# A change to a kernel

A Trainium2 kernel in raw Bass. Each change is traced through the code before it is run; then its result is given, and at the end why.

## The inputs

From the reference program:

~~~python
D_MODEL = 1024
BATCH = 1
SEQ = 512
DEPTH = 1
CHUNK = 64
D_MIX = D_MODEL
LRU_WIDTH = D_MIX // 4
LRU_HEADS = 4
LRU_HEAD_DIM = LRU_WIDTH // LRU_HEADS
CONV_WIDTH = 4
LRU_C = 8.0
FOX_WIDTH = D_MIX // 2
FOX_HEAD_DIM = 64
FOX_HEADS = FOX_WIDTH // FOX_HEAD_DIM
Q_BLOCK = 128
RWKV_WIDTH = D_MIX - LRU_WIDTH - FOX_WIDTH
RWKV_HEAD_DIM = 64
RWKV_HEADS = RWKV_WIDTH // RWKV_HEAD_DIM
DECAY_RANK = 32
AAA_RANK = 32
GATE_RANK = 64
N_GROUPS = 4
EXPERTS_PER_GROUP = 4
N_EXPERTS = N_GROUPS * EXPERTS_PER_GROUP
TOP_K = 2
D_EXPERT = 256
NORM_EPS = 1e-6
GN_EPS = 64e-5
LRU_COLS = 2 * LRU_WIDTH
FOX_COLS = 3 * FOX_WIDTH + FOX_HEADS
RWKV_COLS = 3 * RWKV_WIDTH + DECAY_RANK + AAA_RANK + GATE_RANK
D_IN = LRU_COLS + FOX_COLS + RWKV_COLS
DEPTH_2 = 2
CHUNK_2 = 128
RET_HEADS = 4
RET_QK_DIM = 128
RET_V_DIM = 256
RET_QK_WIDTH = RET_HEADS * RET_QK_DIM
RET_V_WIDTH = RET_HEADS * RET_V_DIM
GMLP_GROUPS = 4
GMLP_WIDTH = D_MODEL
GMLP_GROUP_DIM = GMLP_WIDTH // GMLP_GROUPS
def setup_inputs(seed=0):
    out = dict(first_inputs(seed))
    for name, value in second_inputs(seed + 1).items():
        if name != "x":
            out[name + "_2"] = value
    return out
def setup_inputs(seed=0):
    import zlib
    import numpy as np
    out = dict(_drawn_inputs(seed))
    spreads = {}
    factors = {'lru_ba': 8.0,
     'lru_bx': 8.0,
     'lru_norm_g': 3.165,
     'fox_qnorm_g': 3.039,
     'fox_knorm_g': 4.147,
     'fox_norm_g': 3.015,
     'rwkv_w2': 8.0,
     'rwkv_a0': 3.407,
     'rwkv_kk': 4.609,
     'rwkv_ka': 3.477,
     'rwkv_ln_g': 5.893,
     'rwkv_ln_b': 8.0,
     'norm2_g': 3.059,
     'router_gb': 3.899,
     'router_eb': 5.293,
     'b_ada_2': 3.19,
     'norm1_2': 8.0,
     'norm2_2': 6.185,
     'bs_gmlp_2': 4.513,
     'vnorm_gmlp_2': 28.388,
     'b_pool_2': 51.645,
     'pool_scale_2': 3.768,
     'final_norm_2': 7.975}
    for name, (base, spread) in spreads.items():
        noise = np.random.default_rng([zlib.crc32(name.encode()), seed]).standard_normal(out[name].shape)
        drawn = base * np.exp(spread * noise) if base else spread * noise
        out[name] = __import__('jax').numpy.asarray(drawn.astype(out[name].dtype))
    for name, factor in factors.items():
        out[name] = (out[name] * factor).astype(out[name].dtype)
    return out
~~~

## The kernel

This version passes the check below. Parts that the changes do not touch are left out, as marked.

~~~python
from contextlib import ExitStack, contextmanager
import concourse.bass as bass
import numpy as np
from concourse import mybir
F32 = mybir.dt.float32
F32R = mybir.dt.float32r
I32 = mybir.dt.int32
ALU = mybir.AluOpType
ACT = mybir.ActivationFunctionType
AX = mybir.AxisListType
P = 128
TOK = 512
TB = TOK // P
D = 1024
KT = D // P
SLAB_COLS = 256
SLAB = KT * SLAB_COLS
EPS = 1e-6
GN_EPS = 64e-5
IN1_PAIRS, OUT1_PAIRS = 6, 2
GROUPS, PER_GROUP = 4, 4
# ... lines 22 to 25 left out
W_COLS = GROUPS * PER_GROUP + 1
# ... lines 27 to 33 left out
FF_GROUPS = 4
# ... lines 35 to 40 left out
CH = 64
# ... lines 42 to 53 left out
V1, V1_COLS = _places([
# ... lines 55 to 78 left out
        self.eng, self.done, self.n, self.own = eng, done, 0, 0
    def again(self, eng):
        self.eng = eng
        return self
    def __call__(self, ins, sem=None, value=None):
# ... lines 84 to 98 left out
def build(nc, t):
    with ExitStack() as whole:
        def sb(name, shape, dt=F32, ctx=whole):
            return ctx.enter_context(nc.sbuf_tensor("sb_" + name, shape, dt))
        def over(name, base, skip, shape, dt=F32):
            return nc.alloc_sbuf_tensor_at("sb_" + name, shape, dt, offset=nc.lookup_mloc(base).addr + 4 * skip)
        def sem(name):
            return whole.enter_context(nc.semaphore(name))
# ... lines 107 to 111 left out
        w_hi = [sb(f"w_hi{j}", [P, SLAB], F32R) for j in range(2)]
        w_lo = [sb(f"w_lo{j}", [P, SLAB], F32R) for j in range(2)]
        T = sb("T", [P, 4, TOK])
        ident = sb("ident", [P, P])
        ones = sb("ones", [P, P])
        vec = sb("vec", [P, 512])
        mod = vec[:, V1_COLS:V1_COLS + ADA_COLS]
        pd = [whole.enter_context(nc.psum_tensor(f"pd{i}", [P, TOK], F32)) for i in range(4)]
# ... lines 120 to 123 left out
        slab_done = [sem(f"slab_done{j}") for j in range(2)]
# ... lines 125 to 137 left out
        ahead_hi, ahead_lo, ahead_out = sem("ahead_hi"), sem("ahead_lo"), sem("ahead_out")
        shift_ready, shift_done, shift_kept, shift_turned = (sem(n) for n in (
# ... lines 140 to 145 stand in the diff
            eng.sem_inc(loops_begun, 1)
            return eng.Fori(first, count)
        def split(act, m, j):
            act.wait_ge(raw_loaded[j], 16 * m + 16)
            if not isinstance(m, int) or m > 0:
                act.wait_ge(slab_done[j], m)
            act.copy(w_hi[j][:], raw[j][:]).then_inc(w_hi_ready[j], 1)
        def split_next(act, m, j):
            split(act, m + j, 1 - j)
        def remainder(pool, m, j):
            pool.wait_ge(w_hi_ready[j], m + 1)
            pool.tensor_tensor(w_lo[j][:], raw[j][:], w_hi[j][:].bitcast(F32),
                               ALU.subtract).then_inc(w_lo_ready[j], 1)
        FRONT = (slice(0, SLAB // 2), slice(SLAB // 2, SLAB))
        def split_front(act, m, e):
            act.wait_ge(raw_loaded[0], 16 * m + 16)
            act.copy(w_hi[0][:, FRONT[0]], raw[0][:, FRONT[0]]).then_inc(front_hi, 1)
            act.copy(w_hi[0][:, FRONT[1]], raw[0][:, FRONT[1]]).then_inc(w_hi_ready[0], 1)
# ... lines 164 to 175 left out
        def slab_starts(pe, m, j):
            pe.wait_ge(w_lo_ready[j], m + 1)
            if not isinstance(m, int) or m > 0:
                pe.wait_ge(slab_out[j], m)
        def slab_rows(pe, m, j, hi, lo, ready=None):
            slab_starts(pe, m, j)
            for k in range(KT):
                if ready is not None:
                    pe.wait_ge(ready[0], ready[1] + k + 1)
                slab_piece(pe, j, k, hi, lo)
        def slab_piece(pe, j, k, hi, lo, at=None):
            for f in range(2):
                cols = slice(k * SLAB_COLS + f * P, k * SLAB_COLS + f * P + P)
# ... lines 189 to 198 left out
        def token_piece(pe, j, b, hi, lo):
            out = pd[2 * j + b // 2][:, (b % 2) * SLAB_COLS:(b % 2 + 1) * SLAB_COLS]
            toks = slice(b * P, (b + 1) * P)
            for k in range(KT):
                cols = slice(k * SLAB_COLS, (k + 1) * SLAB_COLS)
# ... lines 204 to 253 left out
        def slabs_to_x(pe, m, hi, lo, ready, u, sq, added, raised=None):
# ... lines 255 to 257 left out
            for f in range(2):
                for k in range(KT):
                    cols = slice(k * SLAB_COLS + f * P, k * SLAB_COLS + f * P + P)
# ... lines 261 to 391 left out
        def norm_vector(dve, v, u, sq, gain, shift=None, m=None):
# ... lines 393 to 396 left out
        def norm_scaled(dve, u, sq, gain, shift=None, v=None, m=None):
# ... lines 398 to 416 left out
        H = over("H", h_hi, 0, [P, 2 * KT, TOK])
# ... lines 418 to 422 left out
        Y = sb("Y", [P, KT, TOK])
        stage = ExitStack()
        M = sb("M", [P, 36, TOK], ctx=stage)
# ... lines 426 to 428 left out
        small = sb("small", [P, 88], ctx=stage)
# ... lines 430 to 442 left out
        S_old, W_sb, U_sb = Y[:, 0, 0:256], Y[:, 0, 256:512], Y[:, 1, 0:256]
        S_bd = (Y[:, 1, 256:512], Y[:, 2, 0:256])
        d_end = small[:, 0:16].rearrange("p (a b) -> p a b", a=2)
        lru_x, lru_g, lb_sum = M[:, 0:2], M[:, 14:16], M[:, 30:32]
        gelu = lru_g
        xc, li, la = Y[:, 6:8], M[:, 18:20], M[:, 16:18]
# ... lines 449 to 461 stand in the diff
            return H[:, h]
        def kz(h):
            return xT[:, 4 + h // 2] if h % 2 == 0 else W[:, 12 + h // 2]
        def spare_row(h):
            return slice(64, 65) if h % 2 == 0 else slice(0, 1)
# ... lines 467 to 476 left out
        def stage_sem(name):
            stage_sems.append(nc.alloc_semaphore(name=name))
            return stage_sems[-1]
        c_loaded = stage_sem("c_loaded")
        squares_added = stage_sem("squares_added")
# ... lines 482 to 484 left out
        kk_raw, kk_sq, kk_sum, kk_root = stage_sem("kk_raw"), stage_sem("kk_sq"), stage_sem("kk_sum"), stage_sem("kk_root")
        kk_max, kk_log = stage_sem("kk_max"), stage_sem("kk_log")
        bonus_in, bonus_sum, cum_ready, prev_ready = (stage_sem(n) for n in (
            "bonus_in", "bonus_sum", "cum_ready", "prev_ready"))
        decays, scaled = stage_sem("decays"), stage_sem("scaled")
        tr_done, tr_out = stage_sem("tr_done"), stage_sem("tr_out")
        gram_done, gram_out, x0_out, x0_ready = (stage_sem(n) for n in (
            "gram_done", "gram_out", "x0_out", "x0_ready"))
        ct_ready, ct_x, ct_x_out, x_ct_x, x_next = (stage_sem(n) for n in (
            "ct_ready", "ct_x", "ct_x_out", "x_ct_x", "x_next"))
        seq_w, seq_w_out, seq_u, seq_u_out, seq_s, seq_s_out, seq_o, seq_o_out = (stage_sem(n) for n in (
            "seq_w", "seq_w_out", "seq_u", "seq_u_out", "seq_s", "seq_s_out", "seq_o", "seq_o_out"))
        ln_mean, ln_cen, ln_sq, ln_var, ln_root, y_rwkv = (stage_sem(n) for n in (
            "ln_mean", "ln_cen", "ln_sq", "ln_var", "ln_root", "y_rwkv"))
        lru_xc, lru_gates, lru_acts, lru_sqrt_in, lru_b, lru_val, lru_sq, lru_sum, lru_root, y_lru = (
            stage_sem(n) for n in ("lru_xc", "lru_gates", "lru_acts", "lru_sqrt_in", "lru_b", "lru_val",
                             "lru_sq", "lru_sum", "lru_root", "y_lru"))
        lru_gelu = stage_sem("lru_gelu")
        qk_log, qk_scale = stage_sem("qk_log"), stage_sem("qk_scale")
        qk_sq, qk_sum, qk_ready, fl_soft, negc_ready = (stage_sem(n) for n in (
# ... lines 505 to 518 stand in the diff
        sums_out, lru_spread, ln_spread = (stage_sem(n) for n in ("sums_out", "lru_spread", "ln_spread"))
# ... lines 520 to 528 stand in the diff
        seq_wu, seq_so = px[0], px[2]
        mixers = ExitStack()
        block = mixers.enter_context(nc.Block())
        @block.sync
        def _(sp):
            for n in range(4):
                sp.dma_start(xT[:, 2 * n:2 * n + 2], t["x"][:, 2 * n:2 * n + 2]).then_inc(x_loaded[n], 16)
            sp.dma_start(ones[:], t["ones"]).then_inc(vec_loaded, 16)
            sp.dma_start(ident[:], t["ident"]).then_inc(vec_loaded, 16)
            sp.dma_start(vec[:, 0:V1_COLS], t["vec1"]).then_inc(vec_loaded, 16)
# ... lines 539 to 572 left out
        def _(pool):
            pool.memset(fl[:], 0.0).then_inc(fl_in, 1)
# ... lines 575 to 578 left out
            pool.wait_ge(slab_done[1], IN1_PAIRS)
            pool.memset(H[64:128, 0:8:2], 0.0).then_inc(qz_zero, 1)
            pool.wait_ge(qz_zero, 1)
            pool.memset(H[64:65, 0:8:2], 1.0).then_inc(qz_ones, 1)
            pool.memset(H[0:64, 1:8:2], 0.0).then_inc(qz_zero, 1)
# ... lines 584 to 590 stand in the diff
            pe.wait_ge(squares_added, 4)
            token_sums(pe, M[:, 0], True, True).then_inc(norm_sum, 1)
            spread_inverse(pe, 0)
            slab_rows(pe, 0, 0, h_hi, h_lo, (h_ready, 0))
            def pieces(m, j, first, count):
# ... lines 596 to 820 left out
            def seq_means():
                pe.wait_ge(seq_s_out, NCH + 1)
                pe.wait_ge(seq_o_out, NCH)
                for j in range(2):
                    pe.matmul((seq_wu, seq_so)[j][:], blk[:], OT[:, j], start=True, stop=True).then_inc(ln_mean, 1)
# ... lines 826 to 833 left out
            def lru_sums(j):
                pe.wait_ge(lru_sq, j + 1)
                for b in range(TB):
                    last = pe.matmul(seq_wu[:, b:b + 1], lru_sqr[:, j, b * P:(b + 1) * P], ones[:, 0:1],
                                     start=False, stop=(j == 1 and b == TB - 1), skip_group_check=True)
                if j == 1:
                    last.then_inc(lru_sum, 1)
            def spread_lru():
                pe.wait_ge(sums_out, 2)
                pe.wait_ge(ln_cen, 2)
                for b in range(TB):
                    last = pe.matmul(seq_so[:, b * P:(b + 1) * P], small[:, 64 + b:65 + b].to_broadcast([P, P]),
                                     ident[:], start=True, stop=True)
                last.then_inc(lru_spread, 1)
            def spread_ln(j):
                if j == 1:
                    pe.wait_ge(y_lru, 2)
# ... lines 851 to 856 left out
            def scores(n):
                h, qb = UNITS[n]
                if n >= 2:
                    pe.wait_ge(sc_exp, n - 1)
                keys = (qb + 1) * P
                out = pd[n % 2]
                if n == 0:
                    pe.wait_ge(slab_out[1], IN1_PAIRS)
# ... lines 865 to 869 left out
                pe.matmul(out[:, 0:keys], qz(h)[:, qb * P:(qb + 1) * P], kz(h)[:, 0:keys],
                          start=True, stop=False)
# ... lines 872 to 878 stand in the diff
                    pe.wait_ge(sc_tr_out, n - 1)
                for b in range(qb + 1):
# ... lines 881 to 900 stand in the diff
                    scores(n)
                if c < NCH:
# ... lines 903 to 905 left out
                if 2 <= n < len(UNITS) + 2:
                    turn(n - 2)
# ... lines 908 to 915 stand in the diff
                    seq_means()
                if n in (11, 12):
                    ln_sums(n - 11)
                if n in (15, 16):
                    lru_sums(n - 15)
                if n == 24:
# ... lines 922 to 934 stand in the diff
            act.preload_act_table(ACT.Sqrt)
            for n in range(4):
                act.wait_ge(x_loaded[n], 16)
                norm_squares(act, M[:, 0:8], [n])
            split(act, 0, 0)
            norm_scalar(act, 0, M[:, 0:8], first=4)
# ... lines 941 to 943 left out
            def store(m, j, dst):
                act.wait_ge(slab_done[j], m + 1)
# ... lines 946 to 950 left out
            act.wait_ge(slab_done[0], 1)
            act.copy(A[:, 6], pd[0][:])
            act.wait_ge(fl_in, 1)
            act.activation(fl[0:8], pd[1][0:8], ACT.Identity,
                           bias=v1("fox_fb", rows=slice(0, 8))).then_inc(slab_out[0], 1)
# ... lines 956 to 1033 left out
            def inverse_root(p):
# ... lines 1035 to 1037 left out
                act.activation(qk_rstd[:, p % 2], sum_bank[p % 2][:], ACT.Ln, bias=EPS,
                               scale=1.0 / 64).then_inc(qk_log, 1)
                act.wait_ge(qk_log, p + 1)
                act.activation(qk_rstd[:, p % 2], qk_rstd[:, p % 2], ACT.Exp, scale=-0.5).then_inc(qk_scale, 1)
            for n in range(TB * INVERSE_LEVELS):
# ... lines 1043 to 1052 left out
                if n == 1:
# ... lines 1054 to 1059 left out
                    for j in range(2):
                        a(act.activation(soft[:, j:j + 1], small[:, 20 + j:21 + j], ACT.Identity,
                                         bias=small[:, 22 + j:23 + j]))
# ... lines 1063 to 1076 left out
            def gate(n):
                dst, bias = ((lr, "lru_ba"), (li, "lru_bx"))[n // 2]
# ... lines 1079 to 1085 left out
            def lb_root(j):
                act.wait_ge(lru_sqrt_in, j + 1)
                act.activation(lb[:, j], lb[:, j], ACT.Sqrt, scale=2.0).then_inc(lru_b, 1)
            def decay(j):
                act.wait_ge(lru_acts, 2)
                act.activation(la[:, j], lr[:, j], ACT.Exp, scale=small[:, 18 + j:19 + j])
                act.activation(lb[:, j], lr[:, j], ACT.Tanh, scale=small[:, 16 + j:17 + j]).then_inc(lru_b, 1)
# ... lines 1093 to 1103 left out
            heads(1)
            def copy_turned(n):
# ... lines 1106 to 1135 stand in the diff
                if BESIDE + n <= NCH:
                    chunk_out(BESIDE + n - 1)
                if 2 <= n < len(UNITS) + 2:
# ... lines 1139 to 1146 stand in the diff
                if n in (0, 1):
                    heads(2 + n)
# ... lines 1149 to 1154 left out
                if n in (12, 14):
                    j = (n - 12) // 2
                    act.wait_ge(lru_val, j + 1)
                    act.activation(lru_sqr[:, j], lh[:, j], ACT.Square).then_inc(lru_sq, 1)
                if n == 21:
                    block_roots(0, 2)
                    act.wait_ge(sums_out, 1)
                    act.activation(small[:, 64:68], small[:, 64:68], ACT.Sqrt, bias=EPS, scale=1.0 / 256)
                    act.activation(small[:, 68:84], small[:, 68:84], ACT.Sqrt, bias=GN_EPS,
                                   scale=1.0 / CH).then_inc(ln_root, 1)
# ... lines 1165 to 1171 stand in the diff
            def ada_begin(n):
                    dve.wait_ge(ada_first_loaded[n % ADA_SLOTS], 16 * (n // ADA_SLOTS) + 16)
# ... lines 1174 to 1176 left out
            sq = M[:, 0:8]
# ... lines 1178 to 1182 left out
            dve.reciprocal(T[:, 1, 0:TB], T[:, 0, 0:TB]).then_inc(norm_inv, 1)
# ... lines 1184 to 1273 left out
            def normalise(p):
                dve.wait_ge(qk_scale, p + 1)
                to, gain = (k_att[:, p], v1("fox_kn")) if p < 4 else (q_raw[:, p - 4], small[:, 30:31])
# ... lines 1277 to 1346 left out
            def chunk_s_out(c):
                dve.wait_ge(seq_s, c + 1)
                for j in range(2):
                    for u in range(2):
                        head, cols = slice(64 * u, 64 * u + 64), slice(j * P + 64 * u, j * P + 64 * u + 64)
# ... lines 1352 to 1376 left out
            def ln_centre(j):
                dve.wait_ge(ln_mean, j + 1)
                v(dve.scalar_tensor_tensor(ln_c[:, j], (seq_wu, seq_so)[j][:], -1.0 / CH, OT[:, j], ALU.mult, ALU.add),
                  ln_cen, j + 1)
            def rwkv_out(j):
                dve.wait_ge(ln_spread, j + 1)
                v(dve.tensor_tensor(ln_p[:, j], ln_p[:, j], (seq_wu, seq_so)[j][:], ALU.mult))
                v(dve.tensor_tensor(Y[:, 6 + j], ln_p[:, j], bonus[:, j], ALU.add), y_rwkv, j + 1)
# ... lines 1385 to 1406 stand in the diff
                    keys = (UNITS[n][1] + 1) * P
                    dve.wait_ge(sc_done, n + 1)
                    if n >= 4:
                        dve.wait_ge(sc_exp, n - 3)
                    v(dve.tensor_reduce(small[:, 32 + n % 4:33 + n % 4], pd[n % 2][:, 0:keys], AX.X, ALU.max,
                                        negate=True), sc_max, n + 1)
                if n == 7:
                    lb_product(0)
# ... lines 1415 to 1428 stand in the diff
                if n in (3, 4):
                    lb_one(n - 3)
# ... lines 1431 to 1447 left out
                    lru_times(1)
                if n == 17:
# ... lines 1450 to 1456 stand in the diff
                    scale_block(n - 22)
                if n == 24:
                    dve.wait_ge(lru_spread, 1)
                    for j in range(2):
                        v(dve.scalar_tensor_tensor(Y[:, j], lh[:, j], v1("lru_norm", j), seq_so[:], ALU.mult,
# ... lines 1462 to 1480 stand in the diff
        b_ada = sb("b_ada", [P, LAYERS * ADA_COLS])
        lay = sb("lay", [P, V2_COLS + ADA_COLS + 16])
        small2 = sb("small2", [P, 72])
        next_mod = sb("next_mod", [P, 16])
        shift_parts = sb("shift_parts", [P, KT, 2], F32R)
# ... lines 1486 to 1531 left out
        moe_hi, moe_lo, moe_used, moe_silu, moe_hid, moe_turned, moe_hT_hi, moe_hT_lo = (
            sem("moe_" + n) for n in ("hi", "lo", "used", "silu", "hid", "turned", "hT_hi", "hT_lo"))
# ... lines 1534 to 1545 left out
        lay_ready, branch_part = sem("lay_ready"), sem("branch_part")
        def lv_(i):
# ... lines 1548 to 1556 stand in the diff
            act.wait_ge(y_ready, yb + 2 * n - 2)
            tj = 2 * j
# ... lines 1559 to 1562 left out
            for f in range(2):
                act.wait_ge(y_val, vb + 2 * n + f + 1)
                act.copy(y_hi[:, bass.ds(2 * n + f, 1)], T[:, tj + f:tj + f + 1]).then_inc(y_hi_ready, 1)
# ... lines 1566 to 1570 left out
        def y_raised(act, vb):
            for f in range(2):
                act.wait_ge(y_val, vb + f + 1)
                act.copy(y_hi[:, f], T[:, f]).then_inc(y_hi_ready, 1)
# ... lines 1575 to 1587 left out
        def round_scalar(act, src, yb):
            for k in range(KT):
                act.copy(y_hi[:, k], src[:, k]).then_inc(y_hi_ready, 1)
        def round_vector(dve, src, yb):
            for k in range(KT):
                dve.wait_ge(y_hi_ready, yb + k + 1)
                dve.tensor_tensor(y_lo[:, k], src[:, k], y_hi[:, k].bitcast(F32), ALU.subtract).then_inc(y_ready, 1)
            dve.wait_ge(y_ready, yb + KT)
        def add_to_x(dve, v, m, j, tile, gate=None, half=None, between=None):
            if half is None:
                dve.wait_ge(slab_done[j], m + 1)
            for f in range(2):
# ... lines 1600 to 1602 left out
                bank = pd[2 * j + f][:].unsqueeze(1)
# ... lines 1604 to 1617 left out
        def _(sp):
# ... lines 1619 to 1622 left out
            load(IN1_PAIRS + 1, (0,))
            for n in range(4):
                sp.dma_start(xT[:, 2 * n:2 * n + 2], t["x"][:, 2 * n:2 * n + 2]).then_inc(x_loaded[n], 16)
# ... lines 1626 to 1632 stand in the diff
            for q in range(MOE_SLABS):
                x, part = slab_use(q)
# ... lines 1635 to 1643 left out
                else:
                    for j in range(2):
                        sp.wait_ge(slab_done[j], LAYERS_AT)
                at = 3 * (x % PER_GROUP) + part
                src = t["moe"][at] if x < PER_GROUP else t["moe"][bass.ds(groups[x // PER_GROUP] + at, 1)]
                sp.dma_start(moe_raw[q % MOE_RAW], src).then_inc(moe_loaded[q % MOE_RAW], 16)
# ... lines 1650 to 1716 left out
        def _(pe):
# ... lines 1718 to 1732 left out
            def token_squares(pair, first):
                for f in range(2):
                    for b in range(TB):
                        last = pe.matmul(px[0][:, b:b + 1], pair[:, f, blocks[b]], ones[:, 0:1],
                                         start=(first and f + b == 0), stop=(not first and f == 1),
                                         skip_group_check=True)
                return last
# ... lines 1740 to 1746 stand in the diff
                    slab_piece(pe, j, k, y_hi, y_lo)
                for k in (2 * n - 2, 2 * n - 1):
# ... lines 1749 to 1780 left out
            for n in range(2 * KT):
                src = (ht_hi, ht_lo)[n % 2]
# ... lines 1783 to 1810 left out
            def gate_up(x, part):
                i = x // PER_GROUP
                hi, lo = hidden_in(i)
# ... lines 1814 to 1822 left out
                for n in range(4):
                    k = 4 * part + n
                    cols = slice(n * TOK, (n + 1) * TOK)
# ... lines 1826 to 1840 left out
            def down(x):
# ... lines 1842 to 1848 left out
                for kt in range(2):
                    hi, lo = hidT_hi[x % 2][:, kt * P:(kt + 1) * P], hidT_lo[x % 2][:, kt * P:(kt + 1) * P]
                    for n in range(2):
                        cols = slice(kt * D + n * TOK, kt * D + (n + 1) * TOK)
# ... lines 1853 to 1899 left out
            for l in range(LAYERS):
# ... lines 1901 to 1981 left out
                def pool_slab(n):
# ... lines 1983 to 1986 left out
                    for gi in range(2):
                        for et in range(2):
                            out = (pd if gi == 0 else px)[2 * j + et][:]
                            for kt in range(2):
                                cols = slice((2 * gi + kt) * SLAB_COLS + et * P,
# ... lines 1992 to 2012 left out
                def up_down(q, last_group=False):
# ... lines 2014 to 2024 left out
                    else:
                        for n in range(4):
                            slab_rows(pe, at + 2 + n // 2, n % 2, y_hi, y_lo, down_ready if n == 0 else None)
                up_down(0)
                with inner(pe, FF_GROUPS - 1, 1) as q:
                    up_down(q)
                up_down(FF_GROUPS - 1, True)
# ... lines 2032 to 2038 stand in the diff
                    act.wait_ge(norm_added, 1)
                act.activation(sq_pairs[n], xT[:, 2 * n:2 * n + 2], ACT.Square).then_inc(norm_sq, 1)
            def keep_turned(k):
                act.wait_ge(ht_done, k + 1)
# ... lines 2043 to 2049 stand in the diff
                    keep_turned(2 * n - 2)
                    keep_turned(2 * n - 1)
            square_pair(3)
            act.preload_act_table(ACT.Sqrt)
# ... lines 2054 to 2056 left out
            act.activation(token_rstd, px[0][:, 0:TB], ACT.Sqrt, bias=EPS, scale=1.0 / D).then_inc(norm_root, 1)
            def moe_split(q):
# ... lines 2059 to 2061 left out
                elif q < 2:
                    act.wait_ge(slab_done[q], LAYERS_AT)
                act.copy(moe_w_hi[q % MOE_W], moe_raw[q % MOE_RAW]).then_inc(moe_hi, 1)
# ... lines 2065 to 2077 left out
            for x in range(EXPERT_STEPS + 1):
# ... lines 2079 to 2102 left out
                scale = weight[:, W_COLS - 1:W_COLS] if x < PER_GROUP else weight[:, bass.ds(s_at, 1)]
# ... lines 2104 to 2109 left out
                if x % PER_GROUP in (1, 2) and i < STAIRS:
# ... lines 2111 to 2113 left out
                    src = (h_hi, h_lo)[half][:, :, bass.ds(at, P)]
# ... lines 2115 to 2128 left out
            for l in range(LAYERS):
# ... lines 2130 to 2223 left out
                act.activation(small2[:, 16:20], small2[:, 12:16], ACT.Sqrt, bias=EPS,
                               scale=1.0 / D).then_inc(vs_root, 1)
# ... lines 2226 to 2317 left out
                act.dma_start(t["out"][:, a0:a1], O[:, a0:a1]).then_inc(out_stored, 16)
            act.wait_ge(out_stored, 80)
# ... lines 2320 to 2326 stand in the diff
                                  ht_hi[:, :, k * P:(k + 1) * P].bitcast(F32), ALU.subtract).then_inc(h_ready, 1)
            for n in range(4):
                dve.wait_ge(x_loaded[n], 32)
                add_to_x(dve, v, IN1_PAIRS + n // 2, n % 2, 4 * (n // 2))
                for k in (2 * n, 2 * n + 1):
                    dve.tensor_scalar(MG[:, k], xT[:, k], v1("norm2", k), None, ALU.mult).then_inc(norm_val, 1)
# ... lines 2333 to 2353 left out
            key = rt[:, 116:132].rearrange("p (b g) -> p b g", b=TB)
# ... lines 2355 to 2500 left out
            for l in range(LAYERS):
# ... lines 2502 to 2610 left out
                for k in range(KT):
# ... lines 2612 to 2614 left out
                    bias = b_sgu[:, (k // 2) * P:(k // 2 + 1) * P].unsqueeze(1).to_broadcast([P, TB, P])
# ... lines 2616 to 2703 left out
    before, upto, eye = (a.astype(np.float32) for a in (cs < cq, cs <= cq, cs == cq))
# ... lines 2705 to 2747 left out
    both = np.concatenate([a["exp_w_gate"][0].reshape(16, KT, P, 256), up.reshape(16, KT, P, 256)], 3)
    both = both.reshape(16, 2, 4, P, TOK).transpose(0, 1, 3, 2, 4).reshape(16, 2, P, SLAB)
# ... lines 2750 to 2753 left out
        cols = {n: slabs_of(w[:, s:e]) for n, s, e in (
            ("q", 0, 512), ("k", 512, 1024), ("v", 1024, 2048), ("g", 2048, 3072), ("u", 3072, 4096),
            ("vs", 4096, 5120), ("p", 5120, 6144))}
        gate = [slabs_of(w[:, 6144 + D * n:6144 + D * (n + 1)]) for n in range(3)]
        br = [slabs_of(a["w_branch_2"][l, n]) for n in range(3)]
        both = [np.stack([gate[n], br[n]], 1).reshape(8, P, SLAB) for n in range(3)]
# ... lines 2760 to 2774 left out
    for name, src in (("norm1", "norm1_g"), ("conv_w", "conv_w"), ("conv_b", "conv_b"), ("lru_ba", "lru_ba"),
                      ("lru_bx", "lru_bx"), ("lru_lambda", "lru_lambda"), ("lru_norm", "lru_norm_g"),
                      ("fox_norm", "fox_norm_g"), ("mu", "rwkv_mu"), ("w0", "rwkv_w0"), ("a0", "rwkv_a0"),
                      ("kk", "rwkv_kk"), ("ka", "rwkv_ka"), ("rk", "rwkv_rk"), ("ln_g", "rwkv_ln_g"),
                      ("ln_b", "rwkv_ln_b"), ("norm2", "norm2_g"), ("c", "c_2"), ("final", "final_norm_2")):
# ... lines 2780 to 2807 left out
        for name, src in (("norm1", "norm1_2"), ("norm2", "norm2_2"), ("vnorm", "vnorm_gmlp_2"),
                          ("b_pool", "b_pool_2"), ("pool_scale", "pool_scale_2")):
# ... lines 2810 to 2833 left out
~~~

## The check

Each version is built for the chip and then run in the instruction-level simulator with its race detector on. The run must end, and the outputs must be finite and agree with the reference within bounds. A version can fail by a data race, a semaphore race, a deadlock, NaN or inf, wrong values, a read of memory that it has not written, or a refusal by the build. The simulator fills memory that was never written with NaN and refuses most reads of bytes that still belong to an earlier tile.

## Change 1, to the kernel above

~~~diff
--- before.py
+++ after.py
@@ -140,6 +140,7 @@
             "shift_ready", "shift_done", "shift_kept", "shift_turned"))
         norm_merged = sem("norm_merged")
         y_val, y_hi_ready, y_ready = sem("y_val"), sem("y_hi_ready"), sem("y_ready")
+        early_ready = sem("early_ready")
         def v1(name, i=0, rows=slice(0, P)):
             return vec[rows, V1[name].start + i:V1[name].start + i + 1]
         def inner(eng, count, first=0):
@@ -449,13 +450,17 @@
         lr, lb = W[:, 2:4], W[:, 8:10]
         lh = lr
         lru_sqr = W[:, 4:6]
-        ln_c, ln_v, ln_p = M[:, 32:34], M[:, 34:36], M[:, 10:12]
+        ln_c, ln_v, ln_p = M[:, 32:34], M[:, 34:36], M[:, 28:30]
         q_raw = T[:, 0:4]
         v_att, k_att = xT[:, 0:4], xT[:, 4:8]
-        o_tok, o_sq = [M[:, n] for n in (0, 1, 8, 9)], T[:, 2]
+        y_hi = over("y_hi", M, 0, [P, KT, TOK], F32R)
+        y_lo = over("y_lo", M, KT * TOK, [P, KT, TOK], F32R)
+        o_sq, o_rstd = H[:, 8:10], T[:, 2]
         qk_square, qk_rstd = Y[:, 2:4], Y[:, 6:8]
         fl_a, fl_b = M[0:8, 0], M[0:8, 1]
-        probs, probsT = H[:, 12:16], M[:, 4:8]
+        probs = H[:, 12:16]
+        def probsT(n):
+            return M[:, 4 + n] if n < 2 else M[:, 24 + n % 4]
         ada_first = [M[:, 12 + 2 * n:14 + 2 * n].rearrange("p a n -> p (a n)") for n in range(ADA_SLOTS)]
         c_row_first = M[:, 18:20].rearrange("p a n -> p (a n)")
         def qz(h):
@@ -505,14 +510,10 @@
             "qk_sq", "qk_sum", "qk_ready", "fl_soft", "negc_ready"))
         sc_done, sc_max, sc_exp, sc_tr, sc_tr_out, sc_pv = (stage_sem(n) for n in (
             "sc_done", "sc_max", "sc_exp", "sc_tr", "sc_tr_out", "sc_pv"))
-        fox_sq, fox_root, fox_scaled, fox_turned, y_fox, fl_in = (stage_sem(n) for n in (
-            "fox_sq", "fox_root", "fox_scaled", "fox_turned", "y_fox", "fl_in"))
-        qk_norm, sc_inv, o_out, o_late = (stage_sem(n) for n in ("qk_norm", "sc_inv", "o_out", "o_late"))
-        def out_there(eng, n):
-            if n < LATE:
-                eng.wait_ge(o_out, n + 1)
-            else:
-                eng.wait_ge(o_late, n - LATE + 1)
+        fox_sq, fox_sum, fox_root, fox_inv, fox_scaled, fl_in = (stage_sem(n) for n in (
+            "fox_sq", "fox_sum", "fox_root", "fox_inv", "fox_scaled", "fl_in"))
+        qk_norm, sc_inv, sc_norm, o_out = (stage_sem(n) for n in ("qk_norm", "sc_inv", "sc_norm", "o_out"))
+        early_hi = stage_sem("early_hi")
         qz_zero, c_row_first_loaded, c_row_first_ready = (stage_sem(n) for n in (
             "qz_zero", "c_row_first_loaded", "c_row_first_ready"))
         ada_first_loaded = [stage_sem(f"ada_first_loaded{n}") for n in range(ADA_SLOTS)]
@@ -520,9 +521,11 @@
         gate_row = [stage_sem(f"gate_row{n}") for n in range(4)]
         qz_ones = stage_sem("qz_ones")
         LAST_LEVEL = TB * (INVERSE_LEVELS - 1)
-        UNITS = [(h, qb) for qb in (3, 2, 1, 0) for h in range(8)]
+        PAIRS_AT = [(qb, g) for qb in (3, 2, 1, 0) for g in range(4)]
+        UNITS = [(2 * g + u, qb) for qb, g in PAIRS_AT for u in range(2)]
+        LAST_OF = {qb: max(p for p in range(16) if PAIRS_AT[p][0] == qb) for qb in range(TB)}
+        BLOCKS = sorted(range(TB), key=lambda qb: LAST_OF[qb])
         BESIDE = 4
-        LATE = 16
         QK_AT = (3, 5, 7, 9, 11, 13, 16, 18)
         turn_bank, sum_bank, out_bank = (px[1], pd[3]), (px[2], px[3]), (px[3], pd[2])
         gate_bank = (px[1], px[3], pd[2], pd[3])
@@ -584,7 +587,26 @@
             pool.wait_ge(qz_zero, 2)
             pool.memset(H[0:1, 1:8:2], 1.0).then_inc(qz_ones, 1)
             pool.wait_ge(qz_ones, 2)
+            def parts_early(hi, lo, src):
+                pool.tensor_copy(hi, src).then_inc(early_hi, 1)
+                pool.wait_ge(early_hi, parts_early.n + 1)
+                pool.tensor_tensor(lo, src, hi.bitcast(F32), ALU.subtract).then_inc(early_ready, 1)
+                parts_early.n += 1
+            parts_early.n = 0
+            def block_parts(i):
+                pool.wait_ge(fox_scaled, i + 1)
+                s = slice(BLOCKS[i] * P, (BLOCKS[i] + 1) * P)
+                parts_early(y_hi[:, 2:6, s], y_lo[:, 2:6, s], Y[:, 2:6, s])
+            block_parts(0)
+            block_parts(1)
+            pool.wait_ge(y_lru, 2)
+            for k in (0, 1):
+                parts_early(y_hi[:, k], y_lo[:, k], Y[:, k])
             remainder(pool, IN1_PAIRS, 0)
+            for k in (6, 7):
+                pool.wait_ge(y_rwkv, k - 5)
+                parts_early(y_hi[:, k], y_lo[:, k], Y[:, k])
+            block_parts(2)
         @block.tensor
         def _(pe):
             pe.wait_ge(vec_loaded, 48)
@@ -872,7 +894,7 @@
                 pe.matmul(out[:, keys - P:keys], ident[:], maskneg, start=False, stop=True).then_inc(sc_done, 1)
             def turn(n):
                 h, qb = UNITS[n]
-                pe.wait_ge(sc_exp, n + 1)
+                pe.wait_ge(sc_norm, n + 1)
                 if n == 0:
                     pe.wait_ge(lru_acts, 4)
                 if n >= 2:
@@ -881,20 +903,30 @@
                     last = pe.transpose(turn_bank[n % 2][:, b * P:(b + 1) * P], probs[:, n % 4, b * P:(b + 1) * P],
                                         ident[:])
                 last.then_inc(sc_tr, 1)
-            def weigh(n):
-                h, qb = UNITS[n]
-                pe.wait_ge(sc_tr_out, n + 1)
-                if n >= 2:
-                    out_there(pe, n - 2)
+            def weigh(p):
+                qb, g = PAIRS_AT[p]
+                pe.wait_ge(sc_tr_out, 2 * p + 2)
+                if p >= 2:
+                    pe.wait_ge(o_out, p - 1)
                 for b in range(qb + 1):
-                    last = pe.matmul(out_bank[n % 2][:, 0:CH], probsT[:, n % 4, b * P:(b + 1) * P],
-                                     v_att[:, b, h * CH:(h + 1) * CH], start=(b == 0), stop=(b == qb))
+                    for u in range(2):
+                        h = 2 * g + u
+                        last = pe.matmul(out_bank[p % 2][u * CH:(u + 1) * CH, 0:P], v_att[:, b, h * CH:(h + 1) * CH],
+                                         probsT(2 * p + u)[:, b * P:(b + 1) * P], start=(b == 0), stop=(b == qb))
                 last.then_inc(sc_pv, 1)
-            def turn_block(i, bank):
-                pe.wait_ge(fox_scaled, i + 1)
-                for k in range(4):
-                    last = pe.transpose(bank[:, k * P:(k + 1) * P], o_tok[i][:, k * P:(k + 1) * P], ident[:])
-                last.then_inc(fox_turned, 1)
+            def block_sums(i, gs=range(4)):
+                for g in gs:
+                    pe.wait_ge(fox_sq, PAIRS_AT.index((BLOCKS[i], g)) + 1)
+                    last = pe.matmul(seq_so[:, (i % 2) * P:(i % 2 + 1) * P], ones[:],
+                                     o_sq[:, i % 2, g * P:(g + 1) * P], start=(g == 0), stop=(g == 3))
+                if 3 in gs:
+                    last.then_inc(fox_sum, 1)
+            def mixed_piece(k):
+                for f in range(2):
+                    cols = slice(k * SLAB_COLS + f * P, k * SLAB_COLS + f * P + P)
+                    pe.matmul(pd[f][:], w_hi[0][:, cols], y_hi[:, k], start=(k == 0), stop=False)
+                    pe.matmul(pd[f][:], w_hi[0][:, cols], y_lo[:, k], start=False, stop=False)
+                    pe.matmul(pd[f][:], w_lo[0][:, cols], y_hi[:, k], start=False, stop=False)
             for n in range(len(UNITS) + 3):
                 c = BESIDE + n
                 if n < len(UNITS):
@@ -908,8 +940,8 @@
                 if c < NCH:
                     chunk_u(c)
                     chunk_known(c)
-                if n >= 3:
-                    weigh(n - 3)
+                if n >= 4 and n % 2 == 0:
+                    weigh((n - 4) // 2)
                 if c < NCH:
                     chunk_s(c)
                 if n == 6:
@@ -922,13 +954,17 @@
                     spread_lru()
                 if n in (25, 26):
                     spread_ln(n - 25)
-                if n in (27, 28):
-                    pe.wait_ge(y_rwkv, n - 26)
-                    turn_block(n - 27, (seq_wu, seq_so)[n - 27])
-            pe.wait_ge(y_fox, 2)
+                for i in range(3):
+                    if n == max(2 * LAST_OF[BLOCKS[i]] + 6, 12):
+                        if i == 2:
+                            pe.wait_ge(y_rwkv, 2)
+                        block_sums(i)
             pe.wait_ge(sc_exp, len(UNITS))
-            for i in range(2, TB):
-                turn_block(i, pd[i - 2])
+            pe.wait_ge(early_ready, 4)
+            slab_starts(pe, IN1_PAIRS, 0)
+            mixed_piece(0)
+            block_sums(3)
+            mixed_piece(1)
         @block.scalar
         def _(act):
             a = steps["scalar"] = Steps(act, scalar_steps)
@@ -1106,30 +1142,26 @@
                 keys = (UNITS[n][1] + 1) * P
                 act.wait_ge(sc_tr, n + 1)
                 if n >= 4:
-                    act.wait_ge(sc_pv, n - 3)
-                act.copy(probsT[:, n % 4, 0:keys], turn_bank[n % 2][:, 0:keys]).then_inc(sc_tr_out, 1)
-            def weighted_out(n):
-                h, i = UNITS[n][0], n // 8
-                if n < LATE:
-                    act.wait_ge(sc_pv, n + 1)
-                    act.wait_ge(sc_inv, n + 1)
-                    act.activation(o_tok[i][:, h * CH:(h + 1) * CH], out_bank[n % 2][:, 0:CH], ACT.Copy,
-                                   scale=small[:, 40 + n % 4:41 + n % 4]).then_inc(o_out, 1)
-                if h == 7:
-                    out_there(act, n)
-                    act.activation(o_sq, o_tok[i], ACT.Square,
-                                   accum_out=small[:, 44 + i:45 + i]).then_inc(fox_sq, 1)
+                    act.wait_ge(sc_pv, (n - 4) // 2 + 1)
+                act.copy(probsT(n)[:, 0:keys], turn_bank[n % 2][:, 0:keys]).then_inc(sc_tr_out, 1)
+            def pair_square(p):
+                qb, g = PAIRS_AT[p]
+                i = BLOCKS.index(qb)
+                act.wait_ge(sc_pv, p + 1)
+                if i >= 2:
+                    act.wait_ge(fox_sum, i - 1)
+                act.activation(o_sq[:, i % 2, g * P:(g + 1) * P], out_bank[p % 2][:, 0:P],
+                               ACT.Square).then_inc(fox_sq, 1)
             def block_roots(i, count):
-                act.wait_ge(fox_sq, i + count)
-                act.activation(small[:, 48 + i:48 + i + count], small[:, 44 + i:44 + i + count], ACT.Sqrt, bias=EPS,
-                               scale=1.0 / 512).then_inc(fox_root, 1)
+                act.wait_ge(fox_sum, i + count)
+                act.activation(o_rstd[:, i * P:(i + count) * P], seq_so[:, (i % 2) * P:(i % 2 + count) * P], ACT.Sqrt,
+                               bias=EPS, scale=1.0 / 512).then_inc(fox_root, 1)
             for n in range(len(UNITS) + 4):
                 if n < len(UNITS):
                     keys = (UNITS[n][1] + 1) * P
                     act.wait_ge(sc_max, n + 1)
                     if n >= 4:
                         act.wait_ge(sc_tr, n - 3)
-                        act.wait_ge(sc_inv, n - 3)
                     act.activation(probs[:, n % 4, 0:keys], pd[n % 2][:, 0:keys], ACT.Exp,
                                    bias=small[:, 32 + n % 4:33 + n % 4],
                                    accum_out=small[:, 36 + n % 4:37 + n % 4]).then_inc(sc_exp, 1)
@@ -1139,8 +1171,8 @@
                     copy_turned(n - 2)
                 if n == len(UNITS) + 1:
                     act.preload_act_table(ACT.Sqrt)
-                if n >= 4:
-                    weighted_out(n - 4)
+                if n >= 5 and n % 2:
+                    pair_square((n - 5) // 2)
                 if n in (8, 9):
                     act.wait_ge(ln_cen, n - 7)
                     act.activation(ln_v[:, n - 8], ln_c[:, n - 8], ACT.Square).then_inc(ln_sq, 1)
@@ -1165,7 +1197,9 @@
                 if n == 26:
                     act.wait_ge(y_lru, 2)
                     split_next(act, IN1_PAIRS - 1, 1)
-            block_roots(2, 2)
+                if n == len(UNITS) + 1:
+                    block_roots(2, 1)
+            block_roots(3, 1)
         @block.vector
         def _(dve):
             v = steps["vector"] = Steps(dve, vector_steps)
@@ -1385,22 +1419,26 @@
             def ln_scaled(j):
                 dve.scalar_tensor_tensor(ln_p[:, j], ln_c[:, j], v1("ln_g", j), g_out[:, j], ALU.mult, ALU.mult)
                 v(dve.scalar_tensor_tensor(bonus[:, j], bonus[:, j], v1("ln_b", j), g_out[:, j], ALU.add, ALU.mult))
+            def block_inverses(i, count, root):
+                dve.wait_ge(fox_root, root)
+                s = slice(i * P, (i + count) * P)
+                v(dve.reciprocal(o_rstd[:, s], o_rstd[:, s]), fox_inv, i + 1)
             def scale_block(i):
-                v(dve.tensor_scalar(o_tok[i], o_tok[i], small[:, 52 + i:53 + i], None, ALU.mult), fox_scaled, i + 1)
-            def block_inverses(i, count):
-                dve.wait_ge(fox_root, 1 if i == 0 else 2)
-                v(dve.reciprocal(small[:, 52 + i:52 + i + count], small[:, 48 + i:48 + i + count]))
-            def block_out(i, bank):
-                dve.wait_ge(fox_turned, i + 1)
-                b = UNITS[8 * i][1]
-                gain = vec[:, V1["fox_norm"]].unsqueeze(2).to_broadcast([P, 4, P])
-                v(dve.tensor_tensor(Y[:, 2:6, b * P:(b + 1) * P], bank[:].rearrange("p (k n) -> p k n", k=4), gain,
-                                    ALU.mult), y_fox, i + 1)
-            def weighted_out(n):
-                h, i = UNITS[n][0], n // 8
-                dve.wait_ge(sc_pv, n + 1)
-                dve.tensor_scalar(o_tok[i][:, h * CH:(h + 1) * CH], out_bank[n % 2][:, 0:CH],
-                                  small[:, 40 + n % 4:41 + n % 4], None, ALU.mult).then_inc(o_late, 1)
+                b = BLOCKS[i]
+                s = slice(b * P, (b + 1) * P)
+                v(dve.tensor_tensor(Y[:, 2:6, s], Y[:, 2:6, s], o_rstd[:, i * P:(i + 1) * P].unsqueeze(1).to_broadcast(
+                    [P, 4, P]), ALU.mult), fox_scaled, i + 1)
+            def normalise_probs(n):
+                keys = (UNITS[n][1] + 1) * P
+                dve.wait_ge(sc_exp, n + 1)
+                v(dve.reciprocal(small[:, 40 + n % 4:41 + n % 4], small[:, 36 + n % 4:37 + n % 4]), sc_inv, n + 1)
+                dve.tensor_scalar(probs[:, n % 4, 0:keys], probs[:, n % 4, 0:keys], small[:, 40 + n % 4:41 + n % 4],
+                                  None, ALU.mult).then_inc(sc_norm, 1)
+            def pair_out(p):
+                qb, g = PAIRS_AT[p]
+                dve.wait_ge(fox_sq, p + 1)
+                v(dve.tensor_scalar(Y[:, 2 + g, qb * P:(qb + 1) * P], out_bank[p % 2][:, 0:P], v1("fox_norm", g), None,
+                                    ALU.mult), o_out, p + 1)
             for n in range(len(UNITS) + 4):
                 c = BESIDE + n
                 if n < len(UNITS):
@@ -1415,14 +1453,10 @@
                     lb_product(1)
                 if c < NCH:
                     chunk_w_out(c)
-                if n >= LATE + 4:
-                    weighted_out(n - 4)
                 if 1 <= n <= len(UNITS):
-                    p = n - 1
-                    dve.wait_ge(sc_exp, p + 1)
-                    if p >= 4:
-                        out_there(dve, p - 4)
-                    v(dve.reciprocal(small[:, 40 + p % 4:41 + p % 4], small[:, 36 + p % 4:37 + p % 4]), sc_inv, p + 1)
+                    normalise_probs(n - 1)
+                if n >= 6 and n % 2 == 0:
+                    pair_out((n - 6) // 2)
                 if c < NCH:
                     chunk_u_out(c)
                     chunk_s_out(c)
@@ -1450,7 +1484,7 @@
                     dve.wait_ge(lru_sum, 1)
                     v(dve.tensor_copy(small[:, 64:84], seq_wu[:, 0:20]), sums_out, 1)
                 if n == 22:
-                    block_inverses(0, 2)
+                    block_inverses(0, 2, 1)
                     dve.wait_ge(ln_root, 1)
                     v(dve.reciprocal(small[:, 64:84], small[:, 64:84]), sums_out, 2)
                 if n in (22, 23):
@@ -1462,19 +1496,18 @@
                                                    ALU.mult), y_lru, j + 1)
                 if n in (25, 26):
                     rwkv_out(n - 25)
-                if n in (28, 29):
-                    block_out(n - 28, (seq_wu, seq_so)[n - 28])
-            block_inverses(2, 2)
-            for i in range(2, TB):
-                scale_block(i)
-            for i in range(2, TB):
-                block_out(i, pd[i - 2])
+                if n == len(UNITS) + 1:
+                    block_inverses(2, 1, 2)
+                    scale_block(2)
+            pair_out(15)
+            block_inverses(3, 1, 3)
         mixers.close()
         stage.close()
         nc.clear_and_free_semaphores(stage_sems)
         nc.all_engine_barrier()
-        y_hi = sb("y_hi", [P, KT, TOK], F32R)
-        y_lo = sb("y_lo", [P, KT, TOK], F32R)
+        y_room = nc.lookup_mloc(sb("y_hi_room", [P, KT, TOK], F32R)).addr
+        sb("y_lo_room", [P, KT, TOK], F32R)
+        assert nc.lookup_mloc(y_hi).addr == y_room
         V, QK, MG = (sb(n, [P, KT, TOK]) for n in ("V", "QK", "MG"))
         O = Y
         v2 = sb("v2", [P, LAYERS, V2_COLS])
@@ -1548,9 +1581,9 @@
             return lay[:, i:i + 1]
         def next_gain(k):
             return next_mod[:, 8 + k:9 + k]
-        Y_LAYERS, Y_PER_LAYER = KT, 5 * KT + 8 * FF_GROUPS
+        Y_LAYERS, Y_PER_LAYER = 1, 5 * KT + 8 * FF_GROUPS
         Y_G, Y_U, Y_PIN, Y_POUT, Y_MG, Y_FF = (KT * n for n in range(6))
-        VAL_LAYERS, VAL_PER_LAYER = 0, 3 * KT + 8 * FF_GROUPS
+        VAL_LAYERS, VAL_PER_LAYER = 1, 3 * KT + 8 * FF_GROUPS
         VAL_G, VAL_U, VAL_POUT, VAL_FF = (KT * n for n in range(4))
         def y_scalar(act, m, j, func, n, yb, vb):
             act.wait_ge(slab_done[j], m + 1)
@@ -1626,7 +1659,7 @@
             load(IN1_PAIRS + 1, (1,))
             sp.dma_start(v2[:], t["vec2"]).then_inc(stage2_loaded, 16)
             sp.dma_start(b_ada[:], t["b_ada"]).then_inc(stage2_loaded, 16)
-            sp.wait_ge(y_ready, KT)
+            sp.wait_ge(y_ready, 1)
             sp.dma_start(tri_s, t["tri"]).then_inc(route_loaded, 16)
             sp.dma_start(iota, t["iota"].partition_broadcast(P)).then_inc(route_loaded, 16)
             groups = {}
@@ -1740,7 +1773,16 @@
             for n in range(4):
                 m, j = IN1_PAIRS + n // 2, n % 2
                 if n == 0:
-                    slab_rows(pe, m, j, y_hi, y_lo, (y_ready, 0))
+                    pe.wait_ge(early_ready, 7)
+                    for k in (6, 7, 2, 3, 4, 5):
+                        if k == 2:
+                            pe.wait_ge(y_ready, 1)
+                        for f in range(2):
+                            cols = slice(k * SLAB_COLS + f * P, k * SLAB_COLS + f * P + P)
+                            pe.matmul(pd[f][:], w_hi[0][:, cols], y_hi[:, k], start=False, stop=False)
+                            pe.matmul(pd[f][:], w_hi[0][:, cols], y_lo[:, k], start=False, stop=False)
+                            last = pe.matmul(pd[f][:], w_lo[0][:, cols], y_hi[:, k], start=False, stop=(k == 5))
+                    last.then_inc(slab_done[0], 1)
                     continue
                 slab_starts(pe, m, j)
                 for k in range(5):
@@ -2032,7 +2074,10 @@
         @block.scalar
         def _(act):
             a = steps["scalar"].again(act)
-            round_scalar(act, Y, 0)
+            last_block = slice(BLOCKS[3] * P, (BLOCKS[3] + 1) * P)
+            split_next(act, IN1_PAIRS, 0)
+            act.wait_ge(y_val, 1)
+            act.copy(y_hi[:, 2:6, last_block], Y[:, 2:6, last_block]).then_inc(y_hi_ready, 1)
             def square_pair(n):
                 act.wait_ge(slab_out[n % 2], IN1_PAIRS + n // 2 + 1)
                 if n == 3:
@@ -2043,7 +2088,7 @@
                 act.copy(ht_hi[:, :, k * P:(k + 1) * P], px[2 + k % 2][:].rearrange(
                     "p (b n) -> p b n", b=TB)).then_inc(norm_hi, 1)
             for n in range(4):
-                if n < 3:
+                if 0 < n < 3:
                     split_next(act, IN1_PAIRS + n // 2, n % 2)
                 if n:
                     square_pair(n - 1)
@@ -2320,7 +2365,13 @@
         @block.vector
         def _(dve):
             v = steps["vector"].again(dve)
-            round_vector(dve, Y, 0)
+            last_block = slice(BLOCKS[3] * P, (BLOCKS[3] + 1) * P)
+            last_rstd = T[:, 2, 3 * P:4 * P].unsqueeze(1).to_broadcast([P, 4, P])
+            dve.tensor_tensor(Y[:, 2:6, last_block], Y[:, 2:6, last_block], last_rstd, ALU.mult).then_inc(y_val, 1)
+            dve.wait_ge(y_hi_ready, 1)
+            dve.tensor_tensor(y_lo[:, 2:6, last_block], Y[:, 2:6, last_block], y_hi[:, 2:6, last_block].bitcast(F32),
+                              ALU.subtract).then_inc(y_ready, 1)
+            dve.wait_ge(y_ready, 1)
             def turned_rest(k):
                 dve.wait_ge(norm_hi, KT + k + 1)
                 dve.tensor_tensor(ht_lo[:, :, k * P:(k + 1) * P], px[2 + k % 2][:].rearrange("p (b n) -> p b n", b=TB),
~~~

### Trace

1. Hunks in diff order.
 - New semaphore `early_ready`.
 - `ln_p` moves to M rows 28:30. `y_hi`/`y_lo` alias M rows 0:8 and 8:16. `o_sq` becomes H rows 8:10, `o_rstd` T row 2, and `probsT(n)` M rows 4, 5, then 24 to 27.
 - Semaphore set: `fox_sum`, `fox_inv`, `sc_norm`, `early_hi` in; `fox_turned`, `y_fox`, `o_late` out. UNITS are paired, `BLOCKS` added.
 - Pool: `parts_early`, `block_parts`.
 - PE: `turn` waits `sc_norm`; `weigh` per pair into `out_bank`; `block_sums` into px[2]; `mixed_piece` into pd[0], pd[1].
 - ACT: `pair_square`, `block_roots` from px[2].
 - DVE: `block_inverses`, `scale_block`, `normalise_probs`, `pair_out`.
 - After the barrier: room for `y_hi`/`y_lo`, `Y_LAYERS` and `VAL_LAYERS` 1, SP wait on `y_ready` 1, PE finishes slab 6, ACT/DVE round the last block.

2. Pair tables: `PAIRS_AT` has 16 entries, qb 3 first. `LAST_OF` is {3:3, 2:7, 1:11, 0:15}, so `BLOCKS` = [3,2,1,0]. `UNITS[2p+u]` is head 2g+u.

3. Is `probsT` reused too soon? Unit 5's copy writes row 25, a first use. Unit 6 writes row 26, last used by unit 2 in pair 1; it waits `sc_pv` (6-4)//2+1 = 2, the end of weigh(1). Unit 31 waits 14, which covers pair 13 (units 26, 27). Rows 4, 5 are read by weigh(0), and the Pool writes y_hi rows 2:6 only after `fox_scaled` 1 at DVE n=22. Closed for the printed accesses; other users of rows 24 to 27 are in left-out lines.

4. Does dropping the ACT wait on `sc_inv` expose `small[:,36+n%4]`? exp(n) waits `sc_tr` n-3, that is turn(n-4), which waits `sc_norm` n-3. normalise_probs(n-4) has then read columns 36 and 40. The rewrite of column 40 waits `sc_exp` n+1, behind the same chain. Closed.

5. The weighted product: lhsT `v_att` [128,64], rhs `probsT` [128,128], output partitions 0:64 or 64:128. The two accumulation groups are open together in one bank but in different quadrants, which the Trainium skill's PSUM page calls independent. weigh(p) waits `o_out` p-1, the read of pair p-2. ACT reads the bank first, and `pair_out` waits `fox_sq` p+1, so ACT and DVE do not collide there.

6. Loop progress. PE n=4: weigh(0) waits `sc_tr_out` 2, given by copy_turned(1) at ACT n=3. PE n=12: block_sums(0) waits `fox_sq` 1 to 4; pair_square(3) is at ACT n=11 after weigh(3) at PE n=10. Middle, n=20: block_sums(1) needs pair 7, weighed at PE 18, squared at ACT 19. n=28: block_sums(2) needs `fox_sq` 12 (ACT 27) and `y_rwkv` 2 (DVE 26). Last: weigh(15) at PE 34 needs `o_out` 14, from pair_out(13) at DVE 32. No cycle in these waits.

7. px[2] contents. Blocks 0 and 1 sit in columns 0:256 until ACT n=21 reads both. spread_lru at PE 24 waits `sums_out` 2, which DVE raises after `block_inverses(0, 2, 1)` has waited `fox_root` 1. That overwrite is ordered.

8. Is block_sums(3) ordered with the read for block 2? ACT n=33 runs copy_turned(31), pair_square(14), then `block_roots(2, 1)`, which reads px[2] columns 0:128. block_sums(3) writes columns 128:256. Its g=0 matmul waits `fox_sq` 13 (ACT n=29) and g=1 waits 14; only g=3 waits 16, issued after the read. PE's preceding waits are `sc_tr_out` 32, `o_out` 14, `sc_exp` 32, `early_ready` 4 and the slab waits, none behind `fox_root` 2. So a PE write and an ACT read of one bank are unordered, if PE gets through mixed_piece(0) before ACT finishes. The skill's PSUM page counts disjoint columns of one bank and quadrant as a collision. This is possible, dependent on timing.

9. Pool parts: each copy raises `early_hi` and the next instruction waits for it, counts 1 to 7. `early_ready` reaches 4 after blocks 0, 1 and rows 0, 1; rows 6, 7 and block 2 give 7. PE's waits of 4 and 7 match. Y rows 0, 1 are final at `y_lru` 2, and `y_lo` rows 6, 7 follow `y_rwkv`.

10. Counts passed to `v(ins, sem, value)`. Printed uses pair one increment with the running total: `sums_out, 1` then `sums_out, 2`; `sc_inv, n + 1`; `o_out, p + 1`; `y_rwkv, j + 1`; `fox_scaled, i + 1` for i = 0, 1, 2. The body of `Steps.__call__` is left out, but these fit "increment by 1, then wait for value". They supply the only visible same-engine wait between the reciprocal of column 40 and its use as a scalar.

11. `fox_inv` under that form: `v(dve.reciprocal(...), fox_inv, i + 1)` sits in `block_inverses`, called with i = 0, 2, 3. Call (0, 2, 1): one increment, total 1, value 1; passes. Call (2, 1, 2) at DVE n=33: total 2, value 3. Call (3, 1, 3): total 3, value 4. Does anything else raise `fox_inv`? No other printed line raises it; count 2 covers two blocks in one instruction and one increment. DVE therefore waits for 3 with the semaphore at 2, and the only next increment is its own later one.

12. Consequence: scale_block(2), pair_out(14) and pair_out(15) never issue; Pool waits for `fox_scaled` 3; the all-engine barrier is never reached.

13. After the barrier: `y_ready` 1, `slab_done[0]` 7 and bases 1, 1 agree. The pd[0], pd[1] accumulation opens with k=0 and closes at k=5, with nothing printed writing those banks between. y_hi's address is asserted. No fault there.

14. Ranking: the `fox_inv` threshold of 3 against a total of 2 is met on every schedule, provided the helper waits for its value as all its other calls imply. The px[2] overlap in step 8 depends on timing and comes near the same point. The forecast is a hang of the Vector engine at n=33, with the bank conflict as the second possibility.

Verdict before the run: it deadlocks (chance of passing: 8 in 100).

### Result

The version failed with a data race.

~~~text
PsumBankConflict: PSUM bank conflict (core 0): PE WRITE(px2) and the earlier Activation READ(px2) both use PSUM bank 6, partitions 0-31, and nothing orders them: the earlier instruction is Activation instruction #253 and engine PE is only synchronized with Activation instructions through #251.
Prior Instruction I-2919 : ACT Activation wait:S[fox_sum]>=3 out=[dt.float32@sb_T_set+1280:[[2048, 128], [1, 128]]] in=[dt.float32@px2_set:[[512, 128], [1, 128]], 0.000001, 0.001953125, 0] func=ActivationFunctionType.Sqrt  update:S[fox_root]++1
Current Instruction I-2319 :  PE Matmult wait:S[fox_sq]>=13 out=[dt.float32@px2_set+128:[[512, 128], [1, 128]]] in=[dt.float32@sb_H_49_set+4608:[[8192, 128], [1, 128]], dt.float32@sb_ones_set:[[128, 128], [1, 128]]] start_tensor_calc=True stop_tensor_calc=False tile_size=(128, 128) tile_position=(0, 0) 
~~~

## Trying a fix

Step 8 found it: instruction I-2319, waiting `fox_sq` 13, is `block_sums(3)` at g=0, writing px[2] columns 128:256 while I-2919, `block_roots(2, 1)`, reads 0:128. PE must wait for `fox_root` 2. Step 11's `fox_inv` threshold likely hangs next; `root` gives totals 1, 2, 3.

~~~diff
--- before.py
+++ after.py
@@ -964,4 +964,5 @@
             slab_starts(pe, IN1_PAIRS, 0)
             mixed_piece(0)
+            pe.wait_ge(fox_root, 2)
             block_sums(3)
             mixed_piece(1)
@@ -1423,5 +1424,5 @@
                 dve.wait_ge(fox_root, root)
                 s = slice(i * P, (i + count) * P)
-                v(dve.reciprocal(o_rstd[:, s], o_rstd[:, s]), fox_inv, i + 1)
+                v(dve.reciprocal(o_rstd[:, s], o_rstd[:, s]), fox_inv, root)
             def scale_block(i):
                 b = BLOCKS[i]
~~~

`fox_root` 2 is raised by the read that conflicts, and that read needs only `fox_sum` 3 and earlier pairs, so the added wait closes no cycle. The third `fox_root` increment follows `fox_sum` 4, hence PE's wait. `fox_inv` now waits for its exact totals. The remaining risk lies after the barrier, where reused rows, counts and left-out readers have not yet been run. Chance of passing: 77 in 100.

The patched version passed the check.

The run confirms the patched version in the simulator; it was not run on a chip. Waiting for `fox_root` 2 cures the conflict, but gives up overlapping block 3's first sums with block 2's root. A separate bank for block 3 is another place to mend. The `fox_inv` hunk, inferred without `Steps.__call__`, was not tested alone. "needs only `fox_sum` 3 and earlier pairs" is false: `copy_turned(31)`, ahead of the read, waits for `sc_tr` 32, from pair 15. PE raises that count at n=33, before the added wait, so the wait still closes no cycle.

## Why change 1 failed

The deciding rule is the checker's: two engines that use one PSUM bank in the same 32-partition quadrant need an order, even at disjoint columns. Before the change ACT took the squares' sums with `accum_out` into `small`, so `block_roots` read `small` and no PSUM bank.

A chip would be harmed whenever the two overlap: the Trainium skill's PSUM page measures a TensorE write against a ScalarE read as `PSUM_COLLISION`, readers mostly receiving wrong data.

The trace in hindsight. Step 8 reached the exact pair. Step 14 ranked it second: "The px[2] overlap in step 8 depends on timing". That assumed a missing order counts only when the two accesses overlap in time; the checker objects to the missing order itself.

The other assumption was that the hang comes first. By steps 6 and 8, PE needs nothing from DVE beyond `o_out` 14, raised at n=32, and Pool's `early_ready` 4 needs only blocks 0 and 1 and `y_lru`. The suspected stall begins at DVE n=33, so `block_sums(3)` still issues its first matmul. The message names that matmul as the current instruction.

Steps 10 to 12 are likely right about a second fault: `fox_inv, i + 1` asks for 3 when only two increments can have been made. No run shows that hang. The patched version passes `fox_inv, root`, with values 1, 2 and 3, so its pass does not settle the point.

To carry over. When two engines use one PSUM bank in the same quadrant, check that a chain of waits puts one access after the other, whichever columns they use; here the added wait puts block 3's first matmul after the read for block 2. When a later hang is also suspected, follow each engine's waits to see whether the unordered pair still executes before everything stops.
